# A change to a kernel

A Trainium2 kernel in Tile for eight cores. Each change is traced through the code before it is run; then its result is given, and at the end why.

## The inputs

From the reference program:

~~~python
D_MODEL = 1024
BATCH = 1
SEQ = 256
DEPTH = 2
N_MIXERS = 2
N_A_LAYERS = (DEPTH + 1) // 2
N_B_LAYERS = DEPTH // 2
N_VRES = max(N_B_LAYERS - 1, 0)
D_FF = 2816
CHUNK = 128
D_SGU = 2 * D_MODEL
SGU_GROUPS = 16
SGU_GROUP_DIM = D_SGU // SGU_GROUPS
RWKV_HEAD = 64
RWKV_HEADS = D_MODEL // RWKV_HEAD
DECAY_LORA = 64
AAA_LORA = 64
MV_LORA = 32
GATE_LORA = 160
GN_EPS = 64e-5
LN_EPS = 1e-5
DN_ALPHA = (2 * DEPTH) ** 0.25
DN_BETA = (8 * DEPTH) ** -0.25
kernel_name = "hybrid_sgu_rwkv7_macaron_deepnorm"
_first_inputs = setup_float32
_narrow_inputs = setup_float32
~~~

The reference program's inputs, by name, type and shape, before any split over the cores:

~~~text
x: bfloat16 [1, 256, 1024]
ln_g: bfloat16 [2, 3, 1024]
ln_b: bfloat16 [2, 3, 1024]
ffn_w_in: bfloat16 [2, 2, 1024, 5632]
ffn_w_out: bfloat16 [2, 2, 2816, 1024]
sgu_w_in: bfloat16 [1, 1024, 4096]
sgu_b_in: bfloat16 [1, 4096]
sgu_ln_g: bfloat16 [1, 2048]
sgu_ln_b: bfloat16 [1, 2048]
sgu_w_sp: bfloat16 [1, 16, 128, 128]
sgu_b_sp: bfloat16 [1, 16, 128]
sgu_w_out: bfloat16 [1, 2048, 1024]
rwkv_mu: bfloat16 [1, 6, 1024]
rwkv_w_rkv: bfloat16 [1, 3, 1024, 1024]
rwkv_w0: bfloat16 [1, 1024]
rwkv_w1: bfloat16 [1, 1024, 64]
rwkv_w2: bfloat16 [1, 64, 1024]
rwkv_a0: bfloat16 [1, 1024]
rwkv_a1: bfloat16 [1, 1024, 64]
rwkv_a2: bfloat16 [1, 64, 1024]
rwkv_v0: bfloat16 [0, 1024]
rwkv_v1: bfloat16 [0, 1024, 32]
rwkv_v2: bfloat16 [0, 32, 1024]
rwkv_g1: bfloat16 [1, 1024, 160]
rwkv_g2: bfloat16 [1, 160, 1024]
rwkv_k_k: bfloat16 [1, 1024]
rwkv_k_a: bfloat16 [1, 1024]
rwkv_r_k: bfloat16 [1, 16, 64]
rwkv_gn_g: bfloat16 [1, 1024]
rwkv_gn_b: bfloat16 [1, 1024]
rwkv_w_o: bfloat16 [1, 1024, 1024]
~~~

## The kernel

This version passes the check below. Parts that the changes do not touch are left out, as marked.

~~~python
import numpy as np
import ml_dtypes
from concourse import mybir
import concourse.bass as bass
BF = mybir.dt.bfloat16
F32 = mybir.dt.float32
I32 = mybir.dt.int32
ACT = mybir.ActivationFunctionType
OP = mybir.AluOpType
AX = mybir.AxisListType
ALPHA = 4.0 ** 0.25
LN_EPS = 1e-5
GN_EPS = 64e-5
EXPMH = float(np.exp(-0.5))
CORES = ("core_a", "core_b", "hbm")
GROUPS = [list(range(8))]
RSQRT_C = float(np.roots([1.0, -4.2, 7.0, -7.0])[np.argmin(np.abs(np.roots([1.0, -4.2, 7.0, -7.0]).imag))].real)
RSQRT_A = RSQRT_C - 4.2
RSQRT_B = 7.0 / RSQRT_C
RSQRT_GUESS = 1597463007.0 - 2.0 ** 23 * float(np.log2(3.2) / 7.0) - 2.0 ** 31
def input_shard_spec():
    return {
# ... lines 23 to 55 left out
C_EYE, C_HEYE, C_MEAN, C_HEAD, C_IU, C_SU, C_R, C_ONES, C_NEYE = 0, 1, 2, 3, 4, 5, 6, 9, 10
def kernel(tc, ins, outs):
    nc = tc.nc
    out = outs[0] if len(outs[0].shape) == 2 else outs[0][0]
    sb = tc.sbuf_pool(name="persist", bufs=1)
    wk = tc.sbuf_pool(name="work", bufs=2)
    ps = tc.psum_pool(name="psum", bufs=1)
    with sb as P, wk as W, ps as PS:
        _build(tc, nc, ins, out, P, W, PS)
class _Task:
    def __init__(self, gen, t, rank=0):
        self.gen, self.t, self.rank, self.end, self.on, self.eng = gen, t, rank, None, None, None
class _Merge:
    def __init__(self, keep_warm):
        self.live, self.free, self.now, self.keep_warm, self.running = [], {"PE": 1.3}, 0.0, keep_warm, None
        self.room, self.spare, self.scarce = {"mm": 7}, {"mm": list(range(7))}, {}
    def spawn(self, gen, t=None, rank=None):
        task = _Task(gen, self.now if t is None else t, self.running.rank if rank is None else rank)
        self.live.append(task)
        return task
    def rel(self, what, bank=0):
        self.room[what] += 1
        self.spare[what].append(bank)
    def _key(self, task):
        return max(task.t, self.free.get(task.eng, 0.0)), task.rank, task.t
# ... lines 81 to 115 left out
    def _kept(self, task):
        return 1 if task.rank >= 1 and any(k.rank < 1 for k in self.live) else 0
    def _blocked(self, task):
        on = task.on
        if on is None:
            return False
        if isinstance(on, str):
            return self.room[on] <= self._kept(task)
        if on.end is None:
            return True
        task.t, task.on = max(task.t, on.end), None
        return False
def _build(tc, nc, ins, out, P, W, PS):
    V, A, G, T, S = nc.vector, nc.scalar, nc.gpsimd, nc.tensor, nc.sync
    cst = _constants()
    NM = cst.shape[1]
    cdram = nc.inline_tensor(cst.reshape(128, NM * 128), name="consts")
    x_in = ins["x"][0]
    xin = [W.tile([128, 1024], BF, name="xin", tag="xc") for h in range(2)]
    C = P.tile([128, NM, 128], BF, name="C")
    S.dma_start(out=C[:, 0], in_=cdram[:, 0:128])
    A.dma_start(out=xin[0][:], in_=x_in[0:128, :])
    A.dma_start(out=xin[1][:], in_=x_in[128:256, :])
    zeros = P.tile([128, 128], BF, name="zeros")
    G.memset(zeros[:], 0.0)
    mhalf = P.tile([128, 2], F32, name="mhalf")
# ... lines 142 to 144 left out
    w_in = [P.tile([128, 8, 704], BF, name=f"w_in{f}") for f in range(4)]
    w_out = [P.tile([128, 3, 1024], BF, name=f"w_out{f}") for f in range(4)]
    def load_ffn_in(f, n):
        i, j = f // 2, f % 2
        src = ins["ffn_w_in"][i, j].rearrange("(p c) e -> p c e", p=128)
        for cc in range(0, 8, n):
            for g in range(2):
                S.dma_start(out=w_in[f][:, cc:cc + n, g * 352:(g + 1) * 352],
                            in_=src[:, cc:cc + n, bass.ds(pid * 352 + g * 2816, 352)])
    def load_ffn_out(f, eng):
        so = ins["ffn_w_out"][f // 2, f % 2]
        for k, m in ((0, 128), (1, 128), (2, 96)):
            for q in range(2):
                cols = slice(q * 512, (q + 1) * 512)
                eng.dma_start(out=w_out[f][0:m, k, cols], in_=so[k * 128:k * 128 + m, cols])
    load_ffn_in(0, 2)
    load_ffn_out(0, S)
    S.dma_start(out=C[:, 1:3].rearrange("p a b -> p (a b)"), in_=cdram[:, 128:3 * 128])
    lng = P.tile([128, 6, 8], BF, name="lng")
    lnb = P.tile([128, 6, 8], BF, name="lnb")
    for i in range(2):
        S.dma_start(out=lng[:, 3 * i:3 * i + 3], in_=ins["ln_g"][i].rearrange("j (p c) -> p j c", p=128))
        S.dma_start(out=lnb[:, 3 * i:3 * i + 3], in_=ins["ln_b"][i].rearrange("j (p c) -> p j c", p=128))
    su_w = P.tile([128, 8, 512], BF, name="su_w")
    su_o = P.tile([128, 2, 1024], BF, name="su_o")
    src = ins["sgu_w_in"][0].rearrange("(p c) e -> p c e", p=128)
    for g in (1, 0):
        for cc in range(0, 8, 2):
            S.dma_start(out=su_w[:, cc:cc + 2, g * 256:(g + 1) * 256],
                        in_=src[:, cc:cc + 2, bass.ds(pid * 256 + g * 2048, 256)])
    su_bu = P.tile([128, 2], BF, name="su_bu")
    su_bv = P.tile([1, 256], BF, name="su_bv")
    S.dma_start(out=su_bu[:], in_=ins["sgu_b_in"][0:1, bass.ds(pid * 256, 256)].rearrange("o (g p) -> p (o g)", p=128))
    S.dma_start(out=su_bv[:], in_=ins["sgu_b_in"][0:1, bass.ds(pid * 256 + 2048, 256)])
    su_sp = P.tile([128, 2, 128], BF, name="su_sp")
    S.dma_start(out=su_sp[:], in_=ins["sgu_w_sp"][0].rearrange("g t s -> t g s"))
    S.dma_start(out=C[:, 3:5].rearrange("p a b -> p (a b)"), in_=cdram[:, 3 * 128:5 * 128])
    S.dma_start(out=C[:, C_ONES], in_=cdram[:, C_ONES * 128:(C_ONES + 1) * 128])
    su_bsp = P.tile([1, 2, 128], BF, name="su_bsp")
    S.dma_start(out=su_bsp[:], in_=ins["sgu_b_sp"][:])
    su_g = P.tile([128, 2], BF, name="su_g")
    S.dma_start(out=su_g[:], in_=ins["sgu_ln_g"][:].rearrange("o (g p) -> p (o g)", p=128))
    su_lb = P.tile([128, 2, 128], BF, name="su_lb")
    S.dma_start(out=su_lb[:].rearrange("p a b -> p (a b)"), in_=ins["sgu_ln_b"][0].partition_broadcast(128))
# ... lines 189 to 196 left out
    S.dma_start(out=C[:, 5:C_ONES].rearrange("p a b -> p (a b)"), in_=cdram[:, 5 * 128:C_ONES * 128])
    S.dma_start(out=C[:, C_NEYE], in_=cdram[:, C_NEYE * 128:(C_NEYE + 1) * 128])
    rk_w = P.tile([128, 3, 8, 128], BF, name="rk_w")
# ... lines 200 to 203 left out
    l1 = P.tile([128, 8, 288], BF, name="l1")
    src = ins["rwkv_w1"][0].rearrange("(p c) e -> p c e", p=128)
    for q in range(2):
        S.dma_start(out=l1[:, 4 * q:4 * q + 4, 0:64], in_=src[:, 4 * q:4 * q + 4])
    src = ins["rwkv_a1"][0].rearrange("(p c) e -> p c e", p=128)
    for q in range(2):
        S.dma_start(out=l1[:, 4 * q:4 * q + 4, 64:128], in_=src[:, 4 * q:4 * q + 4])
    src = ins["rwkv_g1"][0].rearrange("(p c) e -> p c e", p=128)
    for q in range(2):
        S.dma_start(out=l1[:, 4 * q:4 * q + 4, 128:288], in_=src[:, 4 * q:4 * q + 4])
    mu = P.tile([128, 6, 8], BF, name="mu")
    for j in range(6):
        S.dma_start(out=mu[:, j], in_=ins["rwkv_mu"][0, j].rearrange("(p c) -> p c", p=128))
    l2 = P.tile([128, 3, 128], BF, name="l2")
    S.dma_start(out=l2[0:64, 0], in_=ins["rwkv_w2"][0])
    S.dma_start(out=l2[64:128, 0], in_=ins["rwkv_a2"][0])
    S.dma_start(out=l2[:, 1], in_=ins["rwkv_g2"][0, 0:128])
    S.dma_start(out=l2[0:32, 2], in_=ins["rwkv_g2"][0, 128:160])
    rv = P.tile([128, 8], BF, name="rv")
    for n, nm in enumerate(["rwkv_w0", "rwkv_a0", "rwkv_k_k", "rwkv_k_a", "rwkv_gn_g", "rwkv_gn_b"]):
        S.dma_start(out=rv[:, n:n + 1], in_=ins[nm][:].rearrange("o (p q) -> p (o q)", p=128))
    S.dma_start(out=rv[:, 6:7], in_=ins["rwkv_r_k"][0].rearrange("h (n q) -> (h n) q", q=1))
    wo = P.tile([128, 1024], BF, name="wo")
    for q in range(2):
        S.dma_start(out=wo[:, q * 512:(q + 1) * 512], in_=ins["rwkv_w_o"][0, :, q * 512:(q + 1) * 512])
    load_ffn_in(3, 1)
    load_ffn_out(3, S)
    NB = 6
    recv = [[P.tile([128, 8, 128], BF, name=f"recv{b}{h}") for h in range(2)] for b in range(2)] * 3
    xg = [[P.tile([128, 8, 8, 16], BF, name=f"xg{b}{h}") for h in range(2)] for b in range(2)] * 3
    stin = [P.tile([128, 2], F32, name=f"stin{h}") for h in range(2)]
    stout = [P.tile([128, 8, 2], F32, name=f"stout{h}") for h in range(2)]
    fin = [P.tile([16, 1024], BF, name=f"fin{h}") for h in range(2)]
    fout = [P.tile([128, 1024], BF, name=f"fout{h}") for h in range(2)]
    xs = [[P.tile([128, 8, 16], BF, name=f"xs{b}{h}") for h in range(2)] for b in range(NB - 1)]
    shared = [t[:] for r in recv[:2] for t in r] + [t[:] for r in xg[:2] for t in r] + [t[:] for t in stout] + [t[:] for t in fout]
    lngf = P.tile([128, 6, 8], F32, name="lngf")
    lnbf = P.tile([128, 6, 8], F32, name="lnbf")
    banks = [PS.tile([128, 512], F32, name=f"mm{i}", tag=f"mm{i}", bufs=1) for i in range(7)]
    owner = {}
    def mmt(shape=(128, 512), dt=F32):
        bank = M.spare["mm"].pop(0)
        flat = banks[bank][0:shape[0]]
        if dt == BF:
            flat = flat.bitcast(BF)
        n = int(np.prod(shape[1:]))
        view = flat[:, 0:n]
        if len(shape) == 3:
            view = view.rearrange("p (a b) -> p a b", b=shape[2])
        elif len(shape) == 4:
            view = view.rearrange("p (a b c) -> p a b c", b=shape[2], c=shape[3])
        owner[id(view)] = (bank, view)
        return view
    def rel(view):
        M.rel("mm", owner.pop(id(view))[0])
    aeye = P.tile([128, 128], F32, name="aeye")
    xres = [P.tile([128, 8, 16], F32, name=f"xres{h}") for h in range(2)]
    xT0 = W.tile([128, 8, 256], BF, name="xT0", tag="xT0", bufs=1)
    def xap(b, h, c):
        return xg[b - 1][h][:, :, c]
    dummy = PS.tile([128, 512], F32, name="dummy", tag="dummy", bufs=1)
    def keep_warm(n):
        for _ in range(n):
            T.matmul(dummy[:, 0:128], zeros[:], zeros[:], start=True, stop=True)
    M = _Merge(keep_warm)
    eb = C[:, C_EYE].unsqueeze(1).to_broadcast([128, 2, 128])
    def x_transpose(h):
        pt = []
# ... lines 272 to 278 left out
        xh = xT0[:, :, h * 128:(h + 1) * 128]
        yield M.now + 0.1
        V.tensor_copy(xh[:, 0:4], pt[0])
        rel(pt[0])
        A.copy(xh[:, 4:8], pt[1])
        rel(pt[1])
        hold("ACT", 0.5)
        yield "DVE", 0.35, 0.1
        def residual():
            V.tensor_copy(xres[h][:], xh[:, :, bass.ds(dpid * 16, 16)])
            yield "DVE", 0.2, 0.1
        M.spawn(residual(), rank=h + 0.5)
    def hold(eng, busy):
        M.free[eng] = max(M.free.get(eng, 0.0), M.now) + busy
    def rsqrt(v, shape, tag, fill=()):
        fill = list(fill)
        s = 3.2 ** (1.0 / 7.0)
        y, t, p = (W.tile(shape, F32, name=tag + n, tag=tag + n, bufs=1) for n in "ytp")
        V.tensor_scalar(out=y[:].bitcast(I32), in0=v[:].bitcast(I32), scalar1=-0.5, scalar2=RSQRT_GUESS, op0=OP.mult, op1=OP.add)
        yield "DVE", 0.08, 0.13
        V.tensor_tensor(t[:], y[:], y[:], op=OP.mult)
        if fill:
            fill.pop(0)()
        yield "DVE", 0.08, 0.13
        V.tensor_tensor(t[:], t[:], v[:], op=OP.mult)
        if fill:
            fill.pop(0)()
        yield "DVE", 0.08, 0.13
        V.scalar_tensor_tensor(p[:], t[:], RSQRT_A / s ** 2, t[:], op0=OP.add, op1=OP.mult)
        V.scalar_tensor_tensor(y[:], t[:], -RSQRT_C / s ** 2, y[:], op0=OP.add, op1=OP.mult)
        yield "DVE", 0.16, 0.13
        V.scalar_tensor_tensor(y[:], p[:], RSQRT_B / s ** 4, y[:], op0=OP.add, op1=OP.mult)
        yield "DVE", 0.08, 0.13
        return y
    def pool_rsqrt(v, n, tag):
        y = W.tile([128, n], F32, name=tag, tag=tag, bufs=1)
        G.tensor_tensor(y[:], v[:], mhalf[:, 0:n], op=OP.pow)
        yield "Pool", 0.35 + 0.16 * n, 0.15
        return y
    cc_box = []
    def send(dst, srcap, **kw):
        cc, sems = cc_box
        s = sems.pop()
        inc = cc.remote_dma_broadcast_einops(dst, srcap, remote_sem=s, **kw)
        cc.wait_inc(s, inc, acquire=[dst])
    def reduce_scatter(b, h, po):
        me, M.running.rank = M.running.rank, -2 + h
        part = W.tile([128, 8, 8, 16], BF, name="part", tag=f"part{h}", bufs=1)
        pv = part[:].rearrange("p s c t -> p c s t")
        V.tensor_copy(pv[:, 0:4], po[0].rearrange("p c (s t) -> p c s t", s=8))
        rel(po[0])
        A.copy(pv[:, 4:8], po[1].rearrange("p c (s t) -> p c s t", s=8))
        rel(po[1])
        hold("ACT", 0.5)
        yield "DVE", 0.6, 0.1
        send(recv[b][h][:], part[:].rearrange("p s c t -> p s (c t)"), rearrange="R p S f -> S p R f")
        yield "Pool", 0.05, 0.0
        arrives = M.now + (1.85 if M.now > 45 else 2.4)
        yield "acq", "mm"
        pl = mmt()
        T.matmul(pl[:, 0:128], aeye[:], xres[h][:].rearrange("p c t -> p (c t)"), start=True, stop=False)
        yield "PE", 0.27, 0.0
        yield arrives
        M.running.rank = me
        return pl
    def ln_gather(b, h, scaled, pl):
        me, M.running.rank = M.running.rank, -2 + h
        py = pl[:, 0:128]
        py3 = py.rearrange("p (c t) -> p c t", t=16)
        pst = pl[:, 128:160].rearrange("p (s t) -> p s t", t=16)
        for r in range(8):
            T.matmul(py, C[:, C_HEYE if scaled else C_EYE], recv[b][h][:, r], start=False, stop=r == 7)
        yield "PE", 0.53, 0.2
        yy = W.tile([128, 2, 8, 16], BF, name="yy", tag=f"yy{h}", bufs=1)
        A.activation(yy[:, 1], py3, ACT.Square)
        yield "ACT", 0.16, 0.0
        A.copy(yy[:, 0], py3)
        yield "ACT", 0.16, 0.15
        for c in range(8):
            T.matmul(pst, C[:, C_MEAN], yy[:, :, c], start=c == 0, stop=c == 7)
        yield "PE", 0.22, 0.2
        m2 = W.tile([128, 16], F32, name="m2", tag=f"m2{h}", bufs=1)
        mean = W.tile([128, 16], F32, name="mean", tag=f"mean{h}", bufs=1)
        v = W.tile([128, 16], F32, name="v", tag=f"v{h}", bufs=1)
        y = W.tile([128, 8, 16], F32, name="y", tag=f"y{h}", bufs=1)
        V.tensor_copy(mean[:], pst[:, 0])
        yield "DVE", 0.09, 0.13
        V.tensor_tensor(m2[:], mean[:], mean[:], op=OP.mult)
        yield "DVE", 0.08, 0.13
        V.scalar_tensor_tensor(v[:], pst[:, 1], LN_EPS, m2[:], op0=OP.add, op1=OP.subtract)
        yield "DVE", 0.09, 0.13
        bc = lambda ap: ap.unsqueeze(1).to_broadcast([128, 8, 16])
        gb = lambda ap: ap.unsqueeze(2).to_broadcast([128, 8, 16])
        def centre():
            V.tensor_tensor(y[:], py3, bc(mean[:]), op=OP.subtract)
            rel(pl)
            hold("DVE", 0.2)
        def gain():
            V.tensor_tensor(y[:], y[:], gb(lngf[:, b]), op=OP.mult)
            hold("DVE", 0.2)
        r = yield from rsqrt(v, [128, 16], f"lr{h}", [centre, gain])
        V.tensor_tensor(y[:], y[:], bc(r[:]), op=OP.mult)
        yield "DVE", 0.2, 0.13
        if b < NB - 1:
            V.tensor_tensor(xs[b][h][:], y[:], gb(lnbf[:, b]), op=OP.add)
            yield "DVE", 0.2, 0.1
            send(xg[b][h][:].rearrange("p r c t -> p r (c t)"), xs[b][h][:].rearrange("p c t -> p (c t)"),
                 repeat="R p f -> S p R f")
            def residual():
                V.tensor_tensor(xres[h][:], y[:], gb(lnbf[:, b]), op=OP.add)
                yield "DVE", 0.2, 0.13
            M.spawn(residual(), rank=h + 0.5)
            yield "Pool", 0.05, 1.85 if M.now > 45 else 2.4
            M.running.rank = me
        else:
            yb = W.tile([128, 8, 16], BF, name="yb", tag=f"yb{h}", bufs=1)
            V.tensor_tensor(yb[:], y[:], gb(lnbf[:, b]), op=OP.add)
            yield "DVE", 0.2, 0.1
            pf = []
            for q in range(2):
                yield "acq", "mm"
                pf.append(mmt((16, 4, 128), BF))
                for c in range(4):
                    T.transpose(pf[q][:, c], yb[:, 4 * q + c], C[:, C_EYE])
                yield "PE", 0.25, 0.0
            yield M.now + 0.1
            fv = fin[h][:].rearrange("t (p c) -> t c p", c=8)
            V.tensor_copy(fv[:, 0:4], pf[0])
            rel(pf[0])
            A.copy(fv[:, 4:8], pf[1])
            rel(pf[1])
            yield "DVE", 0.6, 0.1
            send(fout[h][:], fin[h][:], repeat="R t f -> S (R t) f")
            yield "Pool", 0.05, 1.85
            S.dma_start(out=out[h * 128:(h + 1) * 128, :], in_=fout[h][:])
    def out_proj(wtiles, acts, tasks=None):
        if tasks:
            yield tasks[0]
        po = []
        for i in range(2):
            yield "acq", "mm"
            po.append(mmt((128, 4, 128)))
        n = len(acts)
        for k in range(n):
            if tasks:
                yield tasks[k]
            wv = wtiles[k].rearrange("f (p c) -> f c p", c=8)
            for c in range(8):
                T.matmul(po[c // 4][:, c % 4], wv[:, c], acts[k], start=k == 0 and c % 4 == 0, stop=k == n - 1,
                         skip_group_check=True)
                if c % 4 == 3:
                    yield "PE", 0.26, 0.0
        yield "PE", 0.0, 0.2
        return po
    FT = [(0, 128), (128, 128), (256, 96)]
    def ln_params():
        A.mul(aeye[:], C[:, C_EYE], ALPHA)
        V.tensor_copy(lngf[:], lng[:])
        V.tensor_copy(lnbf[:], lnb[:])
        yield "DVE", 0.2, 0.1
    def ffn_first():
        yield 4.4
        M.spawn(ln_params(), 12.5, 4)
        ts = [M.spawn(x_transpose(h), 4.4 + 0.8 * h, h) for h in range(2)]
        def one(h):
            yield ts[h]
            yield "acq", "mm"
            pa = mmt((128, 2, 2, 128))
            yield "acq", "mm"
            pb = mmt((128, 1, 2, 128))
            pg = [pa[:, 0], pa[:, 1], pb[:, 0]]
            for c in range(8):
                yield 6.2 + 1.09 * (c // 2)
                for k, (o, m) in enumerate(FT):
                    for g in range(2):
                        T.matmul(pg[k][0:m, g], w_in[0][:, c, g * 352 + o:g * 352 + o + m],
                                 xT0[:, c, h * 128:(h + 1) * 128],
                                 start=c == 0 and g == 0 and k != 1, stop=c == 7, skip_group_check=True)
                yield "PE", 0.4, 0.0
            yield M.now + 0.2
            M.spawn(half(h, (pg, (None, pa, pb))), rank=h)
        M.spawn(one(0), rank=0)
        yield ts[0]
        M.spawn(one(1), M.now + 0.3, 1)
    def ffn(b, h, f, ready=None):
        hT = W.tile([128, 3, 128], BF, name="hT", tag=f"hT{h}", bufs=1)
        def act(k, m, pg, whole):
            th = W.tile([128, 128], F32, name="th", tag=f"th{h}", bufs=3)
            A.activation(th[0:m], pg[0:m, 0], ACT.Silu)
            yield "ACT", 0.16, 0.15
            V.tensor_tensor(hT[0:m, k], th[0:m], pg[0:m, 1], op=OP.mult)
            if whole is not None:
                rel(whole)
            yield "DVE", 0.2, 0.1
        tasks = []
        if ready:
            tasks = [M.spawn(act(k, m, ready[0][k], ready[1][k])) for k, (o, m) in enumerate(FT)]
        for k, (o, m) in enumerate([] if ready else FT):
            yield "acq", "mm"
            pg = mmt((128, 2, 128))
            for g in range(2):
                for c in range(8):
                    T.matmul(pg[0:m, g], w_in[f][:, c, g * 352 + o:g * 352 + o + m], xap(b, h, c),
                             start=c == 0, stop=c == 7)
                    if c % 4 == 3:
                        yield "PE", 0.26, 0.0
            tasks.append(M.spawn(act(k, m, pg, pg), M.now + 0.2))
        po = yield from out_proj([w_out[f][0:m, k] for k, (o, m) in enumerate(FT)],
                                 [hT[0:m, k] for k, (o, m) in enumerate(FT)], tasks)
        pl = yield from reduce_scatter(b, h, po)
        yield from ln_gather(b, h, True, pl)
    def contiguous(b, h):
        xc = W.tile([128, 8, 129], BF, name="xc", tag=f"xc{h}", bufs=1)
        src = xg[b - 1][h][:].rearrange("p r c t -> p c r t")
        for cp, lo in ((V.tensor_copy, 0), (A.copy, 4)):
            cp(xc[:, lo:lo + 4, 1:129].rearrange("p c (r t) -> p c r t", t=16), src[:, lo:lo + 4])
        return xc
    sug = P.tile([128, 2], F32, name="sug")
    subu = P.tile([128, 2], F32, name="subu")
    suWT = P.tile([128, 2, 128], BF, name="suWT")
    suc = P.tile([128, 2, 128], F32, name="suc")
    ones = C[0:1, C_ONES]
    def sgu_prep():
        V.tensor_scalar(out=sug[:], in0=su_g[:], scalar1=float(np.sqrt(8.0)), scalar2=None, op0=OP.mult)
        V.tensor_copy(subu[:], su_bu[:])
        yield "acq", "mm"
        pt = mmt((128, 2, 128), BF)
        for g in range(2):
            T.transpose(pt[:, g], su_sp[:, g], C[:, C_EYE])
        yield "PE", 0.2, 0.2
        V.tensor_tensor(suWT[:], pt[:], C[:, C_IU].unsqueeze(1).to_broadcast([128, 2, 128]), op=OP.mult)
        rel(pt)
        yield "DVE", 0.33, 0.1
        yield "acq", "mm"
        pc = mmt((128, 2, 128))
        for g in range(2):
            T.matmul(pc[:, g], su_lb[:, g], suWT[:, g], start=True, stop=False)
            T.matmul(pc[:, g], ones, su_bsp[:, g], start=False, stop=True)
        yield "PE", 0.3, 0.2
        V.tensor_copy(suc[:], pc[:])
        rel(pc)
        yield "DVE", 0.33, 0.1
    def sgu(b, h):
        xc = contiguous(b, h)
        yield "DVE", 0.5, 0.1
        yield "acq", "mm"
        pv = mmt((128, 256))
        for c in range(8):
            T.matmul(pv[:], xc[:, c, 1:129], su_w[:, c, 256:512], start=c == 0, stop=False)
            if c % 4 == 3:
                yield "PE", 0.45, 0.0
        T.matmul(pv[:], ones, su_bv[:], start=False, stop=True)
        yield "PE", 0.1, 0.2
        v = W.tile([128, 256], F32, name="sv", tag=f"sv{h}", bufs=1)
        uT = W.tile([128, 2, 128], F32, name="uT", tag=f"uT{h}", bufs=1)
        def stats():
            A.activation(v[:], pv[:], ACT.Gelu)
            rel(pv)
            yield "ACT", 1.5, 0.15
            bs = W.tile([128, 6], F32, name="bs", tag=f"bs{h}", bufs=1)
            V.bn_stats(bs[:], v[:])
            yield "DVE", 0.33, 0.13
            mv = W.tile([128, 2], F32, name="mv", tag=f"mv{h}", bufs=1)
            V.bn_aggr(mv[:], bs[:])
            yield "DVE", 0.1, 0.13
            V.tensor_copy(stin[h][:, 0:1], mv[:, 0:1])
            V.scalar_tensor_tensor(stin[h][:, 1:2], mv[:, 0:1], mv[:, 0:1], mv[:, 1:2], op0=OP.mult, op1=OP.add)
            yield "DVE", 0.2, 0.1
            send(stout[h][:], stin[h][:], repeat="R p f -> S p R f")
            yield "Pool", 0.05, 1.3
            ss = W.tile([128, 2], F32, name="ss", tag=f"ss{h}", bufs=1)
            V.tensor_reduce(ss[:], stout[h][:].rearrange("p r f -> p f r"), axis=AX.X, op=OP.add)
            yield "DVE", 0.1, 0.13
            m2 = W.tile([128, 1], F32, name="sm2", tag=f"sm2{h}", bufs=1)
            vv = W.tile([128, 1], F32, name="svv", tag=f"svv{h}", bufs=1)
            V.scalar_tensor_tensor(m2[:], ss[:, 0:1], 0.125, ss[:, 0:1], op0=OP.mult, op1=OP.mult)
            yield "DVE", 0.08, 0.13
            V.scalar_tensor_tensor(vv[:], ss[:, 1:2], 8.0 * LN_EPS, m2[:], op0=OP.add, op1=OP.subtract)
            V.tensor_scalar(out=ss[:, 0:1], in0=ss[:, 0:1], scalar1=0.125, scalar2=None, op0=OP.mult)
            yield "DVE", 0.15, 0.13
            r = yield from pool_rsqrt(vv, 1, f"sr{h}")
            V.tensor_scalar(out=vn[:].rearrange("p a b -> p (a b)"), in0=v[:], scalar1=ss[:, 0:1], scalar2=r[:, 0:1],
                            op0=OP.subtract, op1=OP.mult)
            yield "DVE", 0.3, 0.1
        vn = W.tile([128, 2, 128], BF, name="vn", tag=f"vn{h}", bufs=1)
        st = M.spawn(stats(), M.now + 0.2)
        for g in range(2):
            yield "acq", "mm"
            pu = mmt((128, 128))
            for c in range(8):
                T.matmul(pu[:], su_w[:, c, g * 128:(g + 1) * 128], xap(b, h, c), start=c == 0, stop=c == 7)
                if c % 4 == 3:
                    yield "PE", 0.26, 0.0
            yield "PE", 0.0, 0.2
            A.activation(uT[:, g], pu[:], ACT.Gelu, bias=subu[:, g:g + 1])
            rel(pu)
            yield "ACT", 0.16, 0.0
        yield st
        um = W.tile([128, 2, 128], BF, name="um", tag=f"um{h}", bufs=1)
        tm = W.tile([128, 2, 128], F32, name="tm", tag=f"tm{h}", bufs=1)
        def mix(g):
            yield "acq", "mm"
            pm = mmt((128, 128))
            T.matmul(pm[:], vn[:, g], suWT[:, g], start=True, stop=True)
            yield "PE", 0.06, 0.2
            V.scalar_tensor_tensor(tm[:, g], pm[:], sug[:, g:g + 1], suc[:, g], op0=OP.mult, op1=OP.add)
            rel(pm)
            yield "DVE", 0.2, 0.13
            V.tensor_tensor(um[:, g], tm[:, g], uT[:, g], op=OP.mult)
            yield "DVE", 0.2, 0.1
        tasks = [M.spawn(mix(g)) for g in range(2)]
        po = yield from out_proj([su_o[:, 0], su_o[:, 1]], [um[:, 0], um[:, 1]], tasks)
        pl = yield from reduce_scatter(b, h, po)
        yield from ln_gather(b, h, False, pl)
    rvf = P.tile([128, 16], F32, name="rvf")
    muf = P.tile([128, 6, 8], F32, name="muf")
    rkA = rk_w
    rkB = P.tile([128, 3, 8, 128], BF, name="rkB")
    lA = l1
    lB = P.tile([128, 8, 288], BF, name="lB")
    def rwkv_prep():
        V.tensor_copy(rvf[:, 0:7], rv[:, 0:7])
        V.tensor_copy(muf[:], mu[:])
        yield "DVE", 0.2, 0.13
        V.tensor_scalar(out=rvf[:, 8:12], in0=rvf[:, 0:4], scalar1=0.5, scalar2=None, op0=OP.mult)
        yield "DVE", 0.1, 0.5
        mcol = lambda j, c: muf[:, j, c:c + 1]
        for j, (lo, hi) in ((3, (0, 64)), (4, (64, 128)), (5, (128, 288))):
            for c in range(8):
                A.mul(lB[:, c, lo:hi], l1[:, c, lo:hi], mcol(j, c))
                yield "ACT", 0.2, 0.02
        for q in range(4):
            V.tensor_tensor(lA[:, 2 * q:2 * q + 2], l1[:, 2 * q:2 * q + 2], lB[:, 2 * q:2 * q + 2], op=OP.subtract)
            yield "DVE", 0.4, 0.1
        for n in (1, 0, 2):
            for c in range(8):
                A.mul(rkB[:, n, c], rk_w[:, n, c], mcol(n, c))
                yield "ACT", 0.2, 0.02
            for q in range(2):
                V.tensor_tensor(rkA[:, n, 4 * q:4 * q + 4], rk_w[:, n, 4 * q:4 * q + 4], rkB[:, n, 4 * q:4 * q + 4], op=OP.subtract)
                yield "DVE", 0.4, 0.1
    S0 = P.tile([128, 64], F32, name="S0")
    spare = {}
    state_done = _Task(None, 0.0)
    def rwkv(b, h):
        def wt(nm, shape=(128, 128), dt=F32):
            if len(shape) == 3 and shape[2] == 128 and dt == BF:
                n = shape[1] * 128
                if (h, nm) not in spare:
                    for w in (w_in, w_out):
                        at = spare.get((h, id(w)), 0)
                        if at + n <= w[h].shape[1] * w[h].shape[2]:
# ... lines 631 to 634 left out
                flat = w[h][:].rearrange("p c e -> p (c e)")
                return flat[:, at:at + n].rearrange("p (a b) -> p a b", b=128)
            return W.tile(list(shape), dt, name=nm, tag=f"{nm}{h}", bufs=1)
        sl = [slice(0, 64), slice(64, 128)]
        xcs = []
        if h == 0:
            warm = W.tile([128, 1], F32, name="warm", tag="warm", bufs=1)
            A.activation(warm[:], rvf[:, 0:1], ACT.Exp)
            hold("ACT", 1.4)
        def previous():
            xcs.append(contiguous(b, h))
            hold("ACT", 0.52)
            yield "DVE", 0.4, 0.0
            if h == 0:
                V.memset(xcs[0][:, :, 0:1], 0.0)
            else:
                V.tensor_copy(xcs[0][:, :, 0:1], xg[b - 1][0][:, 7, :, 15:16])
            yield "DVE", 0.08, 0.1
        t_xc = M.spawn(previous())
        aqP, rP = (wt(n, (128, 2, 128), BF) for n in ("aqP", "rP"))
        for t in (aqP, rP):
            G.memset(t[64:128, 0], 0.0)
            G.memset(t[0:64, 1], 0.0)
        def proj(dst, wA, wB):
            for c in range(8):
                T.matmul(dst, wA(c), xap(b, h, c), start=c == 0, stop=False)
                if c % 4 == 3:
                    yield "PE", 0.26, 0.0
            yield t_xc
            xc = xcs[0]
            for c in range(8):
                T.matmul(dst, wB(c), xc[:, c, 0:128], start=False, stop=c == 7)
                if c % 4 == 3:
                    yield "PE", 0.26, 0.0
        yield "acq", "mm"
        pl = mmt((128, 128))
        yield from proj(pl[:], lambda c: lA[:, c, 0:128], lambda c: lB[:, c, 0:128])
        lw, tw, ta = wt("lw", dt=BF), wt("tw"), wt("ta")
        LL, EE, En, cm = wt("LL", (128, 129)), wt("EE", (128, 129)), wt("En"), wt("cm", (128, 2))
# ... lines 674 to 676 left out
        def decay():
            A.activation(lw[0:64], pl[0:64], ACT.Tanh)
            yield "ACT", 0.16, 0.0
            A.copy(lw[64:128], pl[64:128])
            rel(pl)
            hold("ACT", 0.16)
            yield M.now + 0.1
            yield "acq", "mm"
            pw = mmt((128, 128))
# ... lines 686 to 689 left out
            yield "PE", 0.12, 0.2
            A.activation(tw[:], pw[:], ACT.Tanh, bias=rvf[:, 8:9], scale=0.5)
            rel(pw)
            yield "ACT", 0.26, 0.0
            A.activation(ta[:], pa[:], ACT.Tanh, bias=rvf[:, 9:10], scale=0.5)
            rel(pa)
            hold("ACT", 0.26)
            yield M.now + 0.12
            V.tensor_tensor_scan(L, C[:, C_ONES], tw[:], 0.0, op0=OP.add, op1=OP.add)
# ... lines 699 to 741 left out
        def keys2():
            V.tensor_scalar(out=kf[:], in0=ta[:], scalar1=-1.0, scalar2=rvf[:, 11:12], op0=OP.add, op1=OP.mult)
            yield "DVE", 0.2, 0.13
            V.scalar_tensor_tensor(kf[:], kf[:], 1.0, ks[:], op0=OP.add, op1=OP.mult)
            yield "DVE", 0.2, 0.13
            V.tensor_tensor(kT[:], kf[:], En[:], op=OP.mult)
            yield "DVE", 0.2, 0.1
# ... lines 749 to 751 left out
        pr = mmt((128, 128))
# ... lines 753 to 755 left out
        def recept():
            A.copy(rs[:], pr[:])
            rel(pr)
            yield "ACT", 0.16, 0.1
            yield t_key
            for hd in range(2):
                V.tensor_tensor(rP[sl[hd], hd], rs[sl[hd]], Ep[sl[hd]], op=OP.mult)
                yield "DVE", 0.2, 0.1
            V.scalar_tensor_tensor(rkr[:], rs[:], rvf[:, 6:7], kf[:], op0=OP.mult, op1=OP.mult)
            yield "DVE", 0.2, 0.1
# ... lines 766 to 768 left out
        pvv, xc = mmt((128, 128)), xcs[0]
# ... lines 770 to 822 left out
        def score(lhs, rhs, dst, m):
            yield "acq", "mm"
            pz = mmt((128, 2, 128))
            T.matmul(pz, lhs[:], rhs[:], start=True, stop=True)
            yield "PE", 0.13, 0.2
            V.tensor_tensor(dst[:], pz, C[:, m].unsqueeze(1).to_broadcast([128, 2, 128]), op=OP.mult)
            rel(pz)
            yield "DVE", 0.33, 0.1
        def mm2(l0, r0, l1, r1):
            pz = mmt((128, 2, 128))
            T.matmul(pz[:, 0], l0, r0, start=True, stop=True)
            T.matmul(pz[:, 1], l1, r1, start=True, stop=True)
            return pz
        def to_sbuf(dst, pz, n, act):
            if act:
                A.copy(dst, pz)
            else:
                V.tensor_copy(dst, pz)
            rel(pz)
            if act:
                yield "ACT", 0.04 + 0.12 * n, 0.1
            else:
                yield "DVE", 0.07 + 0.13 * n, 0.1
# ... lines 846 to 849 left out
        def inverse(hd):
# ... lines 851 to 880 left out
            XX = bt("XX", 2)
# ... lines 882 to 885 left out
            X, XT = XX[:, 0], XX[:, 1]
# ... lines 887 to 918 left out
            XT = factors[hd][0][1]
# ... lines 920 to 937 left out
        def rest():
            yield t_key
            yield from score(kT, aqP, AkT, C_SU)
            ak_done.end = M.now
            yield t_rec
            yield from score(bT, rP, RbT, C_IU)
            yield from score(kT, rP, RkT, C_IU)
        def start_state():
            yield state_done
            ec = wt("ec", (128, 1))
            A.activation(ec[:], LL[:, 64:65], ACT.Exp, scale=-hE)
            yield "ACT", 0.1, 0.1
            V.tensor_scalar(out=S0z[:], in0=S0[:], scalar1=ec[:], scalar2=None, op0=OP.mult)
            yield "DVE", 0.15, 0.1
        Us = [wt(f"U{hd}", (128, 64), BF) for hd in range(2)]
        def solve(hd):
# ... lines 954 to 957 left out
            yield "acq", "mm"
            pu = mmt((128, 64))
            T.matmul(pu[:], AkT[:, hd], vN[:, sl[hd]], start=True, stop=h == 0)
            if h == 1:
                T.matmul(pu[:], aqP[:, hd], S0z[:], start=False, stop=True)
            yield "PE", 0.08, 0.2
            src = wt(f"t0{hd}", (128, 64), BF)
            V.tensor_scalar(out=src[:], in0=pu[:], scalar1=qn[:, hd:hd + 1], scalar2=None, op0=OP.mult)
            rel(pu)
            yield "DVE", 0.14, 0.1
            for n, (done, lhs) in enumerate(factors[hd]):
                yield done
                dst = Us[hd] if n == 3 else wt(f"t{n + 1}{hd}", (128, 64), BF)
                yield "acq", "mm"
                pu = mmt((128, 64))
                T.matmul(pu, lhs, src[:], start=True, stop=n == 0)
                if n:
                    T.matmul(pu, eye, src[:], start=False, stop=True)
                yield "PE", 0.07, 0.2
                if hd:
                    A.copy(dst[:], pu)
                else:
                    V.tensor_copy(dst[:], pu)
                rel(pu)
                yield "ACT" if hd else "DVE", 0.14, 0.1
                src = dst
        yield key_done
        ak_done, S0z = event(), wt("S0z", (128, 64), BF)
        ts = [M.spawn(inverse(hd)) for hd in range(2)]
        t_rest = M.spawn(rest(), rank=h + 0.3)
        t_s0 = M.spawn(start_state(), rank=h + 0.3) if h else None
        t_gate = M.spawn(gate(), rank=h + 1.4)
        t_sol = [M.spawn(solve(hd), rank=h + 0.1) for hd in range(2)]
        for t in [t_rest, t_val]:
            yield t
        if h == 0:
            def state():
                yield "acq", "mm"
                pS = mmt((128, 64))
                for hd in range(2):
                    T.matmul(pS[sl[hd]], bkN[:, 0, sl[hd]], Us[hd][:], start=True, stop=False)
                    T.matmul(pS[sl[hd]], bkN[:, 1, sl[hd]], vN[:, sl[hd]], start=False, stop=True)
                yield "PE", 0.15, 0.2
                V.tensor_scalar(out=S0[:], in0=pS[:], scalar1=Ep[:, 127:128], scalar2=None, op0=OP.mult)
                rel(pS)
                yield "DVE", 0.15, 0.1
                state_done.end = M.now
            yield "acq", "mm"
            pbn = mmt((128, 2, 128), BF)
            T.transpose(pbn[:, 0], bT[:], C[:, C_EYE])
            T.transpose(pbn[:, 1], kT[:], C[:, C_EYE])
            bkN = wt("bkN", (128, 2, 128), BF)
            A.copy(bkN[:], pbn[:])
            rel(pbn)
            hold("ACT", 0.3)
            yield "PE", 0.13, 0.0
        for t in t_sol:
            yield t
        if h == 0:
            M.spawn(state(), M.now + 0.1)
        yield "acq", "mm"
        py = mmt((128, 2, 64))
        for hd in range(2):
            T.matmul(py[:, hd], RbT[:, hd], Us[hd][:], start=True, stop=False)
            if h == 1:
                T.matmul(py[:, hd], rP[:, hd], S0z[:], start=False, stop=False)
            T.matmul(py[:, hd], RkT[:, hd], vN[:, sl[hd]], start=False, stop=True)
        yield "PE", 0.2, 0.2
        Y = py
# ... lines 1027 to 1032 left out
        yield "DVE", 0.2, 0.13
        V.tensor_scalar(out=gv[:], in0=mv[:, :, 1], scalar1=GN_EPS, scalar2=None, op0=OP.add)
        yield "DVE", 0.08, 0.13
        r = yield from pool_rsqrt(gv, 2, f"gr{h}")
        yn = wt("yn", dt=BF)
        for hd in range(2):
            V.tensor_scalar(out=yn[:, sl[hd]], in0=Y[:, hd], scalar1=mv[:, hd, 0:1], scalar2=r[:, hd:hd + 1],
                            op0=OP.subtract, op1=OP.mult)
        rel(py)
        yield "DVE", 0.25, 0.1
# ... lines 1043 to 1047 left out
        o1, oT = wt("o1"), wt("oT", dt=BF)
        V.scalar_tensor_tensor(o1[:], pyt[:], rvf[:, 4:5], base[:], op0=OP.mult, op1=OP.add)
        rel(pyt)
        yield "DVE", 0.2, 0.13
        V.tensor_tensor(oT[:], o1[:], gT[:], op=OP.mult)
        yield "DVE", 0.2, 0.1
        po = yield from out_proj([wo[:]], [oT[:]])
        pl = yield from reduce_scatter(b, h, po)
        yield from ln_gather(b, h, False, pl)
    prep = []
    def half(h, ready):
        yield from ffn(0, h, 0, ready)
        yield prep[0]
        yield from sgu(1, h)
        yield from ffn(2, h, 1)
        yield from ffn(3, h, 2)
        yield prep[1]
        yield from rwkv(4, h)
        yield from ffn(5, h, 3)
    E = mybir.EngineType
    with tc.collective(replica_groups=GROUPS, shared_outs=shared, sems=2 * (2 * NB + 1)) as cc:
        cc_box.extend([cc, list(cc.sems)])
        with tc.manual_schedule(engines={E.PE, E.Activation, E.DVE, E.Pool}):
            prep.extend([M.spawn(sgu_prep(), 21.0, 4), M.spawn(rwkv_prep(), 58.0, 4)])
            M.spawn(ffn_first(), 0.0, 0)
            M.run()
~~~

## The check

Each version is built for the chip and then run in the instruction-level simulator with its race detector on. The run must end, and the outputs must be finite and agree with the reference within bounds. A version can fail by a data race, a semaphore race, a deadlock, NaN or inf, wrong values, a read of memory that it has not written, or a refusal by the build. The simulator fills memory that was never written with NaN and refuses most reads of bytes that still belong to an earlier tile. Tile gives a tile its slot at its first write; tiles of one tag take their slots in the order in which the code first writes them, while other ready work may be reordered; a deadlock over slots is found when the kernel is built.

## Change 1, to the kernel above

~~~diff
--- before.py
+++ after.py
@@ -236,7 +236,10 @@
     fin = [P.tile([16, 1024], BF, name=f"fin{h}") for h in range(2)]
     fout = [P.tile([128, 1024], BF, name=f"fout{h}") for h in range(2)]
     xs = [[P.tile([128, 8, 16], BF, name=f"xs{b}{h}") for h in range(2)] for b in range(NB - 1)]
-    shared = [t[:] for r in recv[:2] for t in r] + [t[:] for r in xg[:2] for t in r] + [t[:] for t in stout] + [t[:] for t in fout]
+    FOLD = (0, 1, 2, 4)
+    rg = [[P.tile([128, 8, 16], F32, name=f"rg{b}{h}") for h in range(2)] for b in range(2)] * 3
+    rg_sent = {(b, h): _Task(None, 0.0) for b in FOLD for h in range(2)}
+    shared = [t[:] for r in rg[:2] for t in r] + [t[:] for r in recv[:2] for t in r] + [t[:] for r in xg[:2] for t in r] + [t[:] for t in stout] + [t[:] for t in fout]
     lngf = P.tile([128, 6, 8], F32, name="lngf")
     lnbf = P.tile([128, 6, 8], F32, name="lnbf")
     banks = [PS.tile([128, 512], F32, name=f"mm{i}", tag=f"mm{i}", bufs=1) for i in range(7)]
@@ -341,15 +344,90 @@
         yield arrives
         M.running.rank = me
         return pl
+    def ln_fold(b, h, pl, py3, pst, yy, bc, gb):
+        m2, mean, v = (W.tile([128, 16], F32, name=n, tag=f"{n}{h}", bufs=1) for n in ("m2", "mean", "v"))
+        y = W.tile([128, 8, 16], F32, name="y", tag=f"y{h}", bufs=1)
+        got_mean, centred = _Task(None, 0.0), _Task(None, 0.0)
+        def deviation():
+            yield M.now + 0.3
+            yield "acq", "mm"
+            pe = mmt((128, 16))
+            for c in range(8):
+                T.matmul(pe, C[:, C_MEAN], yy[:, 1, c], start=c == 0, stop=c == 7)
+            yield "PE", 0.15, 0.2
+            yield got_mean
+            V.tensor_tensor(m2[:], mean[:], mean[:], op=OP.mult)
+            yield "DVE", 0.08, 0.13
+            V.scalar_tensor_tensor(v[:], pe, LN_EPS, m2[:], op0=OP.add, op1=OP.subtract)
+            rel(pe)
+            yield "DVE", 0.08, 0.13
+            r = yield from rsqrt(v, [128, 16], f"lr{h}")
+            send(rg[b][h][:], r[:], repeat="R p t -> S p R t")
+            yield "Pool", 0.05, 0.0
+            rg_sent[b, h].end = M.now + 1.6
+            yield centred
+            M.running.rank = h + 0.5
+            V.tensor_tensor(y[:], y[:], gb(lngf[:, b]), op=OP.mult)
+            yield "DVE", 0.2, 0.13
+            V.tensor_tensor(y[:], y[:], bc(r[:]), op=OP.mult)
+            yield "DVE", 0.2, 0.13
+            V.tensor_tensor(xres[h][:], y[:], gb(lnbf[:, b]), op=OP.add)
+            yield "DVE", 0.2, 0.13
+        A.copy(yy[:, 0], py3)
+        yield "ACT", 0.16, 0.0
+        A.activation(yy[:, 1], py3, ACT.Square)
+        hold("ACT", 0.16)
+        M.spawn(deviation(), rank=M.running.rank + 0.1)
+        yield M.now + 0.15
+        for c in range(8):
+            T.matmul(pst[:, 0], C[:, C_MEAN], yy[:, 0, c], start=c == 0, stop=c == 7)
+        yield "PE", 0.15, 0.2
+        V.tensor_copy(mean[:], pst[:, 0])
+        yield "DVE", 0.09, 0.13
+        got_mean.end = M.now
+        V.tensor_tensor(y[:], py3, bc(mean[:]), op=OP.subtract)
+        rel(pl)
+        yield "DVE", 0.2, 0.13
+        V.tensor_tensor(xs[b][h][:], y[:], gb(lngf[:, b]), op=OP.mult)
+        yield "DVE", 0.2, 0.1
+        centred.end = M.now
+        send(xg[b][h][:].rearrange("p r c t -> p r (c t)"), xs[b][h][:].rearrange("p c t -> p (c t)"),
+             repeat="R p f -> S p R f")
+        if h == 0 and b:
+            M.spawn(offset({1: 1, 2: 2, 4: 3}[b], b), rank=0.4)
+        yield "Pool", 0.05, 1.85 if M.now > 45 else 2.4
+    fb = [P.tile([128, 3, 2], F32, name=f"fb{f}") for f in range(4)]
+    fb_done = [[_Task(None, 0.0) for k in range(3)] for f in range(4)]
+    def offset(f, b):
+        for k, (o, m) in enumerate(FT):
+            yield "acq", "mm"
+            pf = mmt((128, 2))
+            for g in range(2):
+                for c in range(8):
+                    T.matmul(pf[0:m, g:g + 1], w_in[f][:, c, g * 352 + o:g * 352 + o + m], lnb[:, b, c:c + 1],
+                             start=c == 0, stop=c == 7)
+                yield "PE", 0.53, 0.0
+            yield M.now + 0.2
+            V.tensor_copy(fb[f][0:m, k], pf[0:m])
+            rel(pf)
+            yield "DVE", 0.08, 0.1
+            fb_done[f][k].end = M.now
     def ln_gather(b, h, scaled, pl):
         me, M.running.rank = M.running.rank, -2 + h
+        fold = b in FOLD
         py = pl[:, 0:128]
         py3 = py.rearrange("p (c t) -> p c t", t=16)
         pst = pl[:, 128:160].rearrange("p (s t) -> p s t", t=16)
         for r in range(8):
             T.matmul(py, C[:, C_HEYE if scaled else C_EYE], recv[b][h][:, r], start=False, stop=r == 7)
         yield "PE", 0.53, 0.2
+        bc = lambda ap: ap.unsqueeze(1).to_broadcast([128, 8, 16])
+        gb = lambda ap: ap.unsqueeze(2).to_broadcast([128, 8, 16])
         yy = W.tile([128, 2, 8, 16], BF, name="yy", tag=f"yy{h}", bufs=1)
+        if fold:
+            yield from ln_fold(b, h, pl, py3, pst, yy, bc, gb)
+            M.running.rank = me
+            return
         A.activation(yy[:, 1], py3, ACT.Square)
         yield "ACT", 0.16, 0.0
         A.copy(yy[:, 0], py3)
@@ -367,8 +445,6 @@
         yield "DVE", 0.08, 0.13
         V.scalar_tensor_tensor(v[:], pst[:, 1], LN_EPS, m2[:], op0=OP.add, op1=OP.subtract)
         yield "DVE", 0.09, 0.13
-        bc = lambda ap: ap.unsqueeze(1).to_broadcast([128, 8, 16])
-        gb = lambda ap: ap.unsqueeze(2).to_broadcast([128, 8, 16])
         def centre():
             V.tensor_tensor(y[:], py3, bc(mean[:]), op=OP.subtract)
             rel(pl)
@@ -464,6 +540,18 @@
         hT = W.tile([128, 3, 128], BF, name="hT", tag=f"hT{h}", bufs=1)
         def act(k, m, pg, whole):
             th = W.tile([128, 128], F32, name="th", tag=f"th{h}", bufs=3)
+            if not ready:
+                gu = W.tile([128, 2, 128], F32, name="gu", tag=f"gu{h}", bufs=2)
+                yield rg_sent[b - 1, h]
+                V.tensor_tensor(gu[0:m], pg[0:m], rall(b, h)[0:m].unsqueeze(1).to_broadcast([m, 2, 128]), op=OP.mult)
+                rel(pg)
+                yield "DVE", 0.33, 0.13
+                yield fb_done[f][k]
+                A.activation(th[0:m], gu[0:m, 0], ACT.Silu, bias=fb[f][0:m, k, 0:1])
+                yield "ACT", 0.16, 0.15
+                V.scalar_tensor_tensor(hT[0:m, k], gu[0:m, 1], fb[f][0:m, k, 1:2], th[0:m], op0=OP.add, op1=OP.mult)
+                yield "DVE", 0.2, 0.1
+                return
             A.activation(th[0:m], pg[0:m, 0], ACT.Silu)
             yield "ACT", 0.16, 0.15
             V.tensor_tensor(hT[0:m, k], th[0:m], pg[0:m, 1], op=OP.mult)
@@ -487,6 +575,8 @@
                                  [hT[0:m, k] for k, (o, m) in enumerate(FT)], tasks)
         pl = yield from reduce_scatter(b, h, po)
         yield from ln_gather(b, h, True, pl)
+    def rall(b, h):
+        return rg[b - 1][h][:].rearrange("p r t -> p (r t)")
     def contiguous(b, h):
         xc = W.tile([128, 8, 129], BF, name="xc", tag=f"xc{h}", bufs=1)
         src = xg[b - 1][h][:].rearrange("p r c t -> p c r t")
@@ -495,12 +585,35 @@
         return xc
     sug = P.tile([128, 2], F32, name="sug")
     subu = P.tile([128, 2], F32, name="subu")
+    subv = P.tile([128, 256], F32, name="subv")
+    boff = P.tile([128, 8, 128], BF, name="boff")
+    one = P.tile([1, 1], F32, name="one")
     suWT = P.tile([128, 2, 128], BF, name="suWT")
     suc = P.tile([128, 2, 128], F32, name="suc")
     ones = C[0:1, C_ONES]
     def sgu_prep():
         V.tensor_scalar(out=sug[:], in0=su_g[:], scalar1=float(np.sqrt(8.0)), scalar2=None, op0=OP.mult)
-        V.tensor_copy(subu[:], su_bu[:])
+        V.memset(one[:], 1.0)
+        V.tensor_copy(boff[:], lnb[:, 0].unsqueeze(2).to_broadcast([128, 8, 128]))
+        yield "DVE", 1.2, 0.1
+        yield "acq", "mm"
+        pc = mmt((128, 256))
+        for c in range(8):
+            T.matmul(pc, boff[:, c], su_w[:, c, 256:512], start=c == 0, stop=False)
+        T.matmul(pc, ones, su_bv[:], start=False, stop=True)
+        yield "PE", 1.2, 0.2
+        V.tensor_copy(subv[:], pc)
+        rel(pc)
+        yield "DVE", 0.33, 0.1
+        yield "acq", "mm"
+        pc = mmt((128, 2))
+        for g in range(2):
+            for c in range(8):
+                T.matmul(pc[:, g:g + 1], su_w[:, c, g * 128:(g + 1) * 128], lnb[:, 0, c:c + 1], start=c == 0, stop=c == 7)
+        yield "PE", 1.1, 0.2
+        V.tensor_tensor(subu[:], pc, su_bu[:], op=OP.add)
+        rel(pc)
+        yield "DVE", 0.1, 0.1
         yield "acq", "mm"
         pt = mmt((128, 2, 128), BF)
         for g in range(2):
@@ -524,17 +637,27 @@
         yield "acq", "mm"
         pv = mmt((128, 256))
         for c in range(8):
-            T.matmul(pv[:], xc[:, c, 1:129], su_w[:, c, 256:512], start=c == 0, stop=False)
+            T.matmul(pv[:], xc[:, c, 1:129], su_w[:, c, 256:512], start=c == 0, stop=c == 7)
             if c % 4 == 3:
-                yield "PE", 0.45, 0.0
-        T.matmul(pv[:], ones, su_bv[:], start=False, stop=True)
-        yield "PE", 0.1, 0.2
+                yield "PE", 0.53, 0.0
+        yield M.now + 0.2
         v = W.tile([128, 256], F32, name="sv", tag=f"sv{h}", bufs=1)
         uT = W.tile([128, 2, 128], F32, name="uT", tag=f"uT{h}", bufs=1)
         def stats():
-            A.activation(v[:], pv[:], ACT.Gelu)
+            yield rg_sent[b - 1, h]
+            yield "acq", "mm"
+            pr = mmt((128, 1))
+            T.matmul(pr, rall(b, h)[0:1], one[:], start=True, stop=True)
+            yield "PE", 0.2, 0.2
+            rn = W.tile([128, 1], F32, name="rn", tag=f"rn{h}", bufs=1)
+            V.tensor_copy(rn[:], pr)
+            rel(pr)
+            yield "DVE", 0.08, 0.13
+            V.scalar_tensor_tensor(v[:], pv[:], rn[:, 0:1], subv[:], op0=OP.mult, op1=OP.add)
             rel(pv)
-            yield "ACT", 1.5, 0.15
+            yield "DVE", 0.33, 0.13
+            A.activation(v[:], v[:], ACT.Gelu)
+            yield "ACT", 0.27, 0.15
             bs = W.tile([128, 6], F32, name="bs", tag=f"bs{h}", bufs=1)
             V.bn_stats(bs[:], v[:])
             yield "DVE", 0.33, 0.13
@@ -570,8 +693,11 @@
                 if c % 4 == 3:
                     yield "PE", 0.26, 0.0
             yield "PE", 0.0, 0.2
-            A.activation(uT[:, g], pu[:], ACT.Gelu, bias=subu[:, g:g + 1])
+            yield rg_sent[b - 1, h]
+            V.tensor_tensor(uT[:, g], pu[:], rall(b, h), op=OP.mult)
             rel(pu)
+            yield "DVE", 0.2, 0.13
+            A.activation(uT[:, g], uT[:, g], ACT.Gelu, bias=subu[:, g:g + 1])
             yield "ACT", 0.16, 0.0
         yield st
         um = W.tile([128, 2, 128], BF, name="um", tag=f"um{h}", bufs=1)
@@ -1065,7 +1191,7 @@
         yield from rwkv(4, h)
         yield from ffn(5, h, 3)
     E = mybir.EngineType
-    with tc.collective(replica_groups=GROUPS, shared_outs=shared, sems=2 * (2 * NB + 1)) as cc:
+    with tc.collective(replica_groups=GROUPS, shared_outs=shared, sems=2 * (2 * NB + 1) + 2 * len(FOLD)) as cc:
         cc_box.extend([cc, list(cc.sems)])
         with tc.manual_schedule(engines={E.PE, E.Activation, E.DVE, E.Pool}):
             prep.extend([M.spawn(sgu_prep(), 21.0, 4), M.spawn(rwkv_prep(), 58.0, 4)])
~~~

### Trace

1. Hunks in order.
   - Setup: four F32 `rg` tiles `[128, 8, 16]` (`rg[0]` serves b = 0, 2, 4; `rg[1]` serves b = 1), `rg_sent` events, and `rg` added to `shared`.
   - `ln_fold`, with a spawned `deviation`: tags `m2/mean/v/y{h}` and `lr{h}`, one extra bank `pe`, one extra send.
   - `offset(f, b)`: `fb[f]`, one bank at a time, PE plus DVE.
   - `ln_gather`: branches when b is in `FOLD`; `bc` and `gb` move up.
   - `ffn.act`: tag `gu{h}` with 2 slots; scale by `rall`, bias by `fb`.
   - `sgu_prep`: `one`, `boff`, `subv`, and a new `subu`.
   - `sgu`: the bias matmul goes; `stats` gains bank `pr` and `rn`; `uT` is scaled first.
   - `sems`: plus `2 * len(FOLD)`.

2. Semaphore count. Each send pops one. Before: recv 6×2 = 12, xg 5×2 = 10, `stout` 2, `fout` 2, total 26 = 2·(2·6+1). Added: b in {0,1,2,4} times two halves = 8, so 34 are created and 34 popped. Every send gets its own semaphore.

3. Algebra. The gathered value becomes `xs = (x - mean)*g`; the true input is r·xs + lnb.
   - FFN: `pg*rall`, then Silu with bias `fb[..,0]`, then `(gu[:,1] + fb[..,1]) * th`. `offset` forms W^T·lnb[:, b]; the map `{1: 1, 2: 2, 4: 3}` matches `ffn(2,h,1)`, `ffn(3,h,2)`, `ffn(5,h,3)`.
   - SGU: u rows use `subu = su_bu + W^T lnb[:,0]`. For v, `boff[:, c]` repeats lnb over 128 columns, so every row of `pc` is lnb·W, and `su_bv` is added once. The removed bias matmul is replaced by `subv`, added after scaling, as it must be.
   - b = 3 is not folded, so `rwkv` still sees complete values. The variance is `(pe + LN_EPS) - m2`, with `pe` the mean of squares. All agree.

4. Token order in `rg`: `repeat="R p t -> S p R t"` gives `[128, 8, 16]`, flattened to (r t), the order of xg. C_MEAN yields the mean on every partition, as the old code's use of `mean[:]` also requires, so row 0 is valid for `rall(b, h)[0:1]`. The matmul is lhsT `[1,128]`, rhs `[1,1]`, both F32, out `[128,1]`: a token vector turned into a column. `one` is written by `V.memset` in `sgu_prep`, and `half` waits on `prep[0]` before `sgu`.

5. Can a remote core overwrite `rg[0][h]` while it is read? For b = 2 the sender needs recv 2 from this core. That `part` comes from `ffn(2)`, which follows b = 1, whose `um` depends on both `uT` (which reads `rall`) and `vn` (which depends on `rn`). Each read therefore precedes the send that frees it. For b = 4, the reads in `ffn(3)` feed recv 3 and then recv 4. Local readers wait for `rg_sent`, whose end is set only after `send`, where `acquire=[dst]` stands. Ordered.

6. Is `xres` rewritten before the next residual matmul? The matmul sits in `reduce_scatter` after `out_proj`, which waits for acts (or `mix`) that wait for `rg_sent.end = M.now + 1.6`. `deviation` emits its last three DVE operations, about 1 µs, starting at once after that send, since `centred` is normally set by then. Activation, projection and copies come later still. `_key` takes the earlier-ready task first, so the write precedes the read with over 1 µs to spare.

7. PSUM banks: does holding `pg` until `rg_sent` starve `pe`? Worst case: each half holds three `pg`, six of seven. `deviation` asks for `pe` 0.3 µs after spawn at rank -1.9 or -0.9, where `_kept` is 0. Its own half starts `pg` only after `yield "Pool", 0.05, 1.85`. Rank-1 tasks must also leave one bank while any rank below 1 lives. `offset` frees its bank before asking again and waits on no event. `stats` holds `pv` and wants `pr`; the main `sgu` task meanwhile holds one `pu`. No cycle appears.

8. Written bits: `pst[:, 0]` starts a group in the bank of `py`. The Trainium skill says a start clears bits and not data; `py` has had its last addition at `r == 7`. In `offset` and `pc`, g = 0 finishes before g = 1 starts. `pst[:, 1]` is unwritten and no longer read. Sound.

9. Slots: `gu{h}` has two, and three acts run per FFN. Could act 2 write `gu` before act 0 makes its last read? On an in-order DVE that would be a deadlock. Take xs sent at 0:
   - xg counts as there at 1.9. Each `pg` costs 4×0.26 = 1.04 of PE, so acts start near 3.1, 4.2 and 5.2.
   - r is sent about 0.9 after xs (rsqrt of five steps), so `rg_sent` ends near 2.6, before act 0.
   - Act 0: 0.46 for gu, 0.31 for Silu, so its last read is emitted near 3.9, before 5.2.
   - `fb_done[f][0]`: `offset` starts at 0, about 1.5 µs for k = 0, ready before 3.6.

   Trouble needs `rg_sent` later than about 4.4, or `fb` k = 0 later than about 5. On a tie `deviation` has rank below 0, so DVE load delays it little; `offset` at rank 0.4 competes on PE with the other half, with some 3 µs of slack. The body of `run` is left out, so this margin is computed, not certain.

10. Other tags. The next b's first `y`, `m2` and `lr` writes come after `xres`, hence after every old access. `yy[:, 1]` is read by `pe` before the next b. `rel` gets the very object returned by `mmt` in each new place.

11. Operands. New DVE operations take at most one PSUM input each (for example `pg`, `pv`, `pu`, `pc`) with any other in SBUF; `fb` rows are limited to `0:m`, written and read alike. GpSimd only sends. w_in[1] is recycled by `rwkv(4,1)` long after `offset(1)`.

12. Space: rg 2048, gu 4096, subv 1024, boff 2048 and small ones, about 9.2 KiB per partition. With these the visible tiles reach about 181 KiB before rwkv's own work tiles, some declared in left-out lines, so the total cannot be formed; a rough 20 KiB for them stays below 208 KiB.

13. Weighing. No certain fault was met. The riskiest new access is act 2's write into a two-slot `gu{h}`, closed by the 1.04 µs spacing from `yield "PE", 0.26, 0.0` in the `pg` loop against act 0's chain of about 0.8 µs. The leftover risks are that slot deadlock, then space. The forecast is a pass.

Verdict before the run: it passes the check (chance of passing: 71 in 100).

### Result

The version deadlocked.

~~~text
concourse.bass_interp.DeadlockException: Deadlock detected!
Tile gu_2755 (needed by I-2756, InstTensorTensor from kernel.py::546) is waiting for a slot of tag 'gu0' of pool 'work' (bufs=2); all of that tag's slots are held by gu_2688, gu_2730.
If the tiles on a line above must be live at the same time, raise bufs= for their tag or give some of them another tag.
Core 0, ins I-2760, InstTensorScalarPtr from kernel.py::313 deadlocked waiting for instruction I-2756, InstTensorTensor from kernel.py::546 to start in instruction I-2760
Core 0, ins I-2763, InstTensorScalarPtr from kernel.py::552 deadlocked waiting for instruction I-2760, InstTensorScalarPtr from kernel.py::313 to start in instruction I-2763
Core 0, ins I-2765, InstRemoteDMABroadcastHostgenTriggerAnt from kernel.py::325 deadlocked waiting for instruction I-2760, InstTensorScalarPtr from kernel.py::313 to complete in instruction I-2765
Core 0, ins I-2766, InstRemoteWaitInc from kernel.py::326 deadlocked waiting for instruction I-2765, InstRemoteDMABroadcastHostgenTriggerAnt from kernel.py::325 to complete in instruction I-2766
Core 0, ins I-2767, InstTensorTensor from kernel.py::370 deadlocked waiting for instruction I-2763, InstTensorScalarPtr from kernel.py::552 to start in instruction I-2767
Core 0, ins I-2782, InstTensorTensor from kernel.py::372 deadlocked waiting for instruction I-2760, InstTensorScalarPtr from kernel.py::313 to complete in instruction I-2782
Core 0, ins I-2782, InstTensorTensor from kernel.py::372 deadlocked waiting for instruction I-2767, InstTensorTensor from kernel.py::370 to complete in instruction I-2782
Core 0, ins I-2783, InstTensorTensor from kernel.py::374 deadlocked waiting for instruction I-2782, InstTensorTensor from kernel.py::372 to complete in instruction I-2783
Core 0, ins I-2784, InstMatmult from kernel.py::503 deadlocked waiting for instruction I-2763, InstTensorScalarPtr from kernel.py::552 to complete in instruction I-2784
Core 0,
~~~

## Trying a fix

Step 9's slot deadlock. I-2756 (line 546) needs gu_2755 while gu_2688 and gu_2730 hold both gu0 slots. I-2763, a line 552 read that frees one, follows it on DVE behind rsqrt's I-2760. The message is cut. Three acts need three slots.

~~~diff
--- before.py
+++ after.py
@@ -540,7 +540,6 @@
         hT = W.tile([128, 3, 128], BF, name="hT", tag=f"hT{h}", bufs=1)
         def act(k, m, pg, whole):
-            th = W.tile([128, 128], F32, name="th", tag=f"th{h}", bufs=3)
             if not ready:
-                gu = W.tile([128, 2, 128], F32, name="gu", tag=f"gu{h}", bufs=2)
+                gu = W.tile([128, 2, 128], F32, name="gu", tag=f"th{h}", bufs=3)
                 yield rg_sent[b - 1, h]
                 V.tensor_tensor(gu[0:m], pg[0:m], rall(b, h)[0:m].unsqueeze(1).to_broadcast([m, 2, 128]), op=OP.mult)
@@ -548,9 +547,10 @@
                 yield "DVE", 0.33, 0.13
                 yield fb_done[f][k]
-                A.activation(th[0:m], gu[0:m, 0], ACT.Silu, bias=fb[f][0:m, k, 0:1])
+                A.activation(gu[0:m, 0], gu[0:m, 0], ACT.Silu, bias=fb[f][0:m, k, 0:1])
                 yield "ACT", 0.16, 0.15
-                V.scalar_tensor_tensor(hT[0:m, k], gu[0:m, 1], fb[f][0:m, k, 1:2], th[0:m], op0=OP.add, op1=OP.mult)
+                V.scalar_tensor_tensor(hT[0:m, k], gu[0:m, 1], fb[f][0:m, k, 1:2], gu[0:m, 0], op0=OP.add, op1=OP.mult)
                 yield "DVE", 0.2, 0.1
                 return
+            th = W.tile([128, 128], F32, name="th", tag=f"th{h}", bufs=3)
             A.activation(th[0:m], pg[0:m, 0], ACT.Silu)
             yield "ACT", 0.16, 0.15
~~~

Each of the three acts now has its own slot, and out_proj waits for all three before the same half starts another FFN, so no emission order can close this cycle. Silu in place lets gu share the th tag: 6 KiB for both halves against 7 KiB before. The estimated times are unchanged. What may remain is a hidden fault such as xres timing, or a numerical or remote-ordering fault that the deadlock kept from running. Chance of passing: 80 in 100.

The patched version passed the check.

The run confirms that three slots end the deadlock and that nothing it hid fails the check; the patched version was not run on a chip. The patch cures the fault for the check, adds no order and gives up no overlap. The shared tag and in-place Silu serve space and were not tested apart from the slot count. "I-2763 (a line 552 read that frees one)" is an inference: the message does not tie that read to a tile.

## Why change 1 failed

The rule comes from the code. A tag needs as many slots as there are tasks that can have written their tile and not yet finished reading it, unless a read that frees a slot is sure to be emitted before the extra write, or does not wait for anything behind that write. Inside `tc.manual_schedule`, which here lists DVE, DVE runs its instructions in the order emitted, so a write on it that waits for a slot also holds back a later DVE read that would free it. Before the change each `act` used only `th`, whose tag already had `bufs=3`.

On a chip. The build stops while the instructions are being ordered, so no program exists and nothing reaches a chip.

The trace in hindsight. Step 9 asked the right question and closed it wrongly. It placed act 0's last read "near 3.9, before 5.2" using the `yield` costs of one half alone, and step 13 then called the 1.04 spacing of `yield "PE", 0.26, 0.0` what closed the risk. Those costs shape the schedule but order nothing between acts.

The printed code showed how little was needed. If `rg_sent` lets three waiting acts go together, the writes fall at about 0, 0.33 and 0.66, while act 0's read cannot come before 0.46 + 0.31 = 0.77. The wait on `fb_done` was treated as early, although `offset` runs at rank 0.4 and loses ties on PE to rank 0 and below. Which of these delayed the read is not shown. The line above, `tag=f"th{h}", bufs=3`, already gave the three acts three slots.

The forecast in step 13 rested on that margin and was wrong. Steps 2 and 8 hold.

To carry over. When sibling tasks share a tag, compare its `bufs` with the number of tasks that can have written and not yet finished reading. If there are fewer slots, look for something that puts a freeing read ahead of the extra write in the emitted order, such as an event or the code order of one task, or check that the freeing read depends on nothing behind that write. Estimated costs guarantee neither.
